# A change to a kernel

A Trainium2 kernel in raw Bass. Each change is traced through the code before it is run; then its result is given, and at the end why.

## The inputs

From the reference program:

~~~python
D_MODEL = 1024
BATCH = 1
SEQ = 1024
DEPTH = 1
DEC_BATCH = 1
DEC_SEQ = 64
PAST_LEN = 1024
CHUNK = 64
NORM_EPS = 1e-6
LOG_FLOOR = 1e-30
HG_HEADS = 4
HG_DK = 128
HG_DV = 128
HG_KW = HG_HEADS * HG_DK
HG_W = HG_HEADS * HG_DV
GLA_HEADS = 4
GLA_DK = 64
GLA_DV = 128
GLA_KW = GLA_HEADS * GLA_DK
GLA_W = GLA_HEADS * GLA_DV
GLA_GATE_RANK = 16
GLA_GATE_NORM = 16.0
IN_SPLITS = (HG_KW, HG_KW, HG_W, HG_W, GLA_KW, GLA_KW, GLA_W, GLA_W, GLA_GATE_RANK, D_MODEL, D_MODEL)
IN_COLS = sum(IN_SPLITS)
N_GROUPS = 4
EXPERTS_PER_GROUP = 8
N_EXPERTS = N_GROUPS * EXPERTS_PER_GROUP
TOPK_IN_GROUP = 2
D_EXPERT = 512
MOE_BLOCK = 128
kernel_name = 'hybrid_hgrn2_gla_hmoe_stream_step'
_drawn_inputs = setup_inputs
def setup_inputs(seed: int = 0) -> dict:
    key = jax.random.key(seed)
    ks = jax.random.split(key, 32)
    f32 = jnp.float32
    def nrm(k, shape, scale):
        return jax.random.normal(k, shape, f32) * scale
    D = D_MODEL
    return {
        'x_prompt': nrm(ks[0], (BATCH, SEQ, D), 1.0),
        'x_sample': nrm(ks[1], (DEC_BATCH, DEC_SEQ, D), 1.0),
        'c_prompt': nrm(ks[2], (BATCH, D), 1.0),
        'c_sample': nrm(ks[3], (DEC_BATCH, D), 1.0),
        'state_hgrn': nrm(ks[4], (DEPTH, DEC_BATCH, HG_HEADS, HG_DK, HG_DV), 0.5),
        'state_gla': nrm(ks[5], (DEPTH, DEC_BATCH, GLA_HEADS, GLA_DK, GLA_DV), 2.0),
        'w_ada': nrm(ks[6], (DEPTH, D, 6 * D), 0.5 * D ** -0.5),
        'b_ada': nrm(ks[7], (DEPTH, 6 * D), 0.02),
        'norm_mix': 1.0 + nrm(ks[8], (DEPTH, D), 0.02),
        'norm_ffn': 1.0 + nrm(ks[9], (DEPTH, D), 0.02),
        'w_in': nrm(ks[10], (DEPTH, D, IN_COLS), D ** -0.5),
        'hg_lb': nrm(ks[11], (DEPTH, HG_KW), 0.5),
        'hg_onorm': 1.0 + nrm(ks[12], (DEPTH, HG_DV), 0.02),
        'w_gk2': nrm(ks[13], (DEPTH, GLA_GATE_RANK, GLA_KW), GLA_GATE_RANK ** -0.5),
        'b_gk': nrm(ks[14], (DEPTH, GLA_KW), 0.1),
        'gla_onorm': 1.0 + nrm(ks[15], (DEPTH, GLA_DV), 0.02),
        'w_br_a': nrm(ks[16], (DEPTH, HG_W, D), HG_W ** -0.5),
        'w_br_b': nrm(ks[17], (DEPTH, GLA_W, D), GLA_W ** -0.5),
        'w_out': nrm(ks[18], (DEPTH, D, D), D ** -0.5),
        'w_rg': nrm(ks[19], (DEPTH, D, N_GROUPS), D ** -0.5),
        'b_rg': nrm(ks[20], (DEPTH, N_GROUPS), 0.01),
        'w_re': nrm(ks[21], (DEPTH, D, N_EXPERTS), D ** -0.5),
        'b_re': nrm(ks[22], (DEPTH, N_EXPERTS), 0.01),
        'w_e_gate': nrm(ks[23], (DEPTH, N_EXPERTS, D, D_EXPERT), D ** -0.5),
        'w_e_up': nrm(ks[24], (DEPTH, N_EXPERTS, D, D_EXPERT), D ** -0.5),
        'w_e_down': nrm(ks[25], (DEPTH, N_EXPERTS, D_EXPERT, D), D_EXPERT ** -0.5),
        'norm_final': 1.0 + nrm(ks[26], (D,), 0.02),
    }
def setup_inputs(seed=0):
    import zlib
    import numpy as np
    out = dict(_drawn_inputs(seed))
    spreads = {}
    factors = {'state_hgrn': 8.0,
     'norm_ffn': 5.388,
     'hg_onorm': 8.0,
     'gla_onorm': 8.0,
     'b_rg': 8.0,
     'b_re': 8.0,
     'norm_final': 2.776}
    for name, (base, spread) in spreads.items():
        noise = np.random.default_rng([zlib.crc32(name.encode()), seed]).standard_normal(out[name].shape)
        drawn = base * np.exp(spread * noise) if base else spread * noise
        out[name] = __import__('jax').numpy.asarray(drawn.astype(out[name].dtype))
    for name, factor in factors.items():
        out[name] = (out[name] * factor).astype(out[name].dtype)
    return out
~~~

## The kernel

This version passes the check below. Parts that the changes do not touch are left out, as marked.

~~~python
from contextlib import ExitStack
from dataclasses import dataclass
from typing import Callable
import numpy as np
import concourse.bass as bass
from concourse import mybir
F32 = mybir.dt.float32
F32R = mybir.dt.float32r
BF16 = mybir.dt.bfloat16
I32 = mybir.dt.int32
U32 = mybir.dt.uint32
ALU = mybir.AluOpType
ACT = mybir.ActivationFunctionType
AX = mybir.AxisListType
P = 128
D = 1024
KD = D // P
# ... lines 18 to 20 left out
NT = T_PROMPT // P
TILES = [(i * P, P) for i in range(NT)] + [(T_PROMPT, T_SAMPLE)]
COLS = [(0, 364), (364, 364), (728, 360)]
# ... lines 24 to 31 left out
HALVES = (64, 32, 16, 8, 4, 2, 1)
# ... lines 33 to 47 left out
class Stage:
# ... lines 49 to 55 left out
    def sb(self, name, shape, dtype=F32, side="left"):
        self.starts[name] = -(-self.nc.sbuf_base // 32) * 32
        return self.ctx.enter_context(self.nc.sbuf_tensor(f"{self.name}_{name}", shape, dtype, side=side))
    def keep_clear(self, start, size):
        at = -(-self.nc.sbuf_base // 32) * 32
        assert at <= start
        self.sb(f"clear{start}", [P, (start + size - at) // 4])
    def over(self, name, other, start, shape, dtype=F32):
        return self.nc.alloc_sbuf_tensor_at(f"{self.name}_{name}", shape, dtype, offset=self.starts[other] + start)
    def psum(self, name, shape, dtype=F32):
        return self.ctx.enter_context(self.nc.psum_tensor(f"{self.name}_psum_{name}", shape, dtype))
    def sem(self, name):
        s = self.nc.alloc_semaphore(f"{self.name}_{name}")
        self.sems.append(s)
        return s
    def soft_sem(self, name):
        s = self.nc.alloc_semaphore(f"{self.name}_{name}")
        self.soft.append(s)
        return s
    def block(self):
# ... lines 76 to 89 left out
class Conditioning:
    loads: Callable
# ... lines 92 to 106 left out
def condition(nc, a, s, h, h_hi, h_lo, ident, eps, spaces):
# ... lines 108 to 114 left out
    w = [s.over(f"ada{j}", "k0", 16384 * i, [P, KD, AC]) for i, j in enumerate((0, 2, 1, 3))]
# ... lines 116 to 124 left out
    c_cols, stat, scale, shift = spaces["c_cols"], spaces["stat"], spaces["scale"], spaces["shift"]
# ... lines 126 to 128 left out
    p_ada = [spaces["p_tok"][:, P:2 * P], spaces["p_u"][:, 0:P]]
    ORDER = [0, 2, 1, 3]
    place = {j: i for i, j in enumerate(ORDER)}
# ... lines 132 to 141 left out
    w_ada = a["w_ada"].rearrange("l (k p) c -> p (l k) c", p=P)
# ... lines 143 to 149 left out
    def load_ada(sp, j):
        sp.dma_start(w[j][:, :, :], w_ada[:, :, j * AC:(j + 1) * AC]).then_inc(ada_in[j], 16)
    def loads(sp):
# ... lines 153 to 180 left out
        c0, n = COLS[c]
# ... lines 182 to 238 left out
    def affine(act, part, blocks=(0, HK)):
        half, c = divmod(part, len(COLS))
# ... lines 241 to 251 left out
        V = nc.vector
# ... lines 253 to 255 left out
        V.scalar_tensor_tensor(out=q[3], in0=q[0], scalar=EPS, in1=q[2], op0=ALU.add, op1=ALU.mult).then_inc(rstd_dve, 1)
        dve.wait_ge(rstd_dve, 3 * i + 1)
        V.scalar_tensor_tensor(out=q[4], in0=q[3], scalar=-0.5, in1=q[2], op0=ALU.mult, op1=ALU.mult).then_inc(rstd_dve, 1)
        dve.wait_ge(rstd_dve, 3 * i + 2)
        V.scalar_tensor_tensor(out=q[5], in0=q[4], scalar=1.5, in1=q[2], op0=ALU.add, op1=ALU.mult).then_inc(rstd_dve, 1)
# ... lines 261 to 270 left out
    def keep_ada(dve, j):
        dve.wait_ge(ada_done, place[j] + 1)
        if j == ORDER[0]:
            dve.wait_ge(bias_in, 64)
        for r in range(4):
            rr = slice(32 * r, 32 * r + 2)
            m = nc.vector.tensor_tensor(mod[rr, j, :], p_ada[place[j] % 2][rr, :], mod[rr, j, :], ALU.add)
        m.then_inc(ada_kept, 1)
    def set_affine(dve, half):
        dve.wait_ge(mod_turned, half + 1)
        ks = slice(half * (KD // 2), (half + 1) * (KD // 2))
# ... lines 282 to 286 left out
    def prepare(dve):
        V = nc.vector
        dve.wait_ge(c_act, 3)
        V.scalar_tensor_tensor(out=c_tmp[:, :], in0=small[0:2 * KD, :], scalar=0.0, in1=c_tmp[:, :],
                               op0=ALU.min, op1=ALU.subtract).then_inc(c_dve, 1)
# ... lines 292 to 294 left out
        V.tensor_copy(c_cols[:, :, :], p_small[:, 0:2 * KD].rearrange("p (g k) -> p k g", g=2)).then_inc(c_ready, 1)
# ... lines 296 to 334 left out
        c0, n = COLS[c]
# ... lines 336 to 338 left out
    def ada(pe, j):
        pe.wait_ge(ada_in[j], 16)
        if place[j] >= 2:
            pe.wait_ge(ada_kept, place[j] - 1)
            pe.wait_ge(affine_ready, 1)
        for k in range(KD):
            for r in range(4):
                m = nc.tensor.matmul(p_ada[place[j] % 2][32 * r:32 * r + 2, :], c_cols[:, k, :],
# ... lines 347 to 375 left out
    return Conditioning(loads=loads, more_loads=more_loads, last_rows=last_rows, full_rows=full_rows, set_up=set_up, round_channels=round_channels, normalise=normalise,
                        prepare=prepare, keep_ada=keep_ada, set_affine=set_affine, low_channels=low_channels,
                        turn_rows=turn_rows, turn=turn, ada=ada, turn_mod=turn_mod, sems=[turned_act, turned_dve, lo_done, sumsq])
def mixers(nc, a, h, h_hi, h_lo, m_hi, m_lo, merged, ident, mod_d, mix_d, gate_d, outs, consts, ahead):
    UNITS = [("gla", 0), ("gla", 1), ("hg", 0), ("hg", 1), ("hg", 2), ("hg", 3)]
    NU, NC = len(UNITS), len(COLS)
    SUB = [2 if kind == "gla" else 1 for kind, _ in UNITS]
    NS = [(NT + 1) * n for n in SUB]
    HG = [kind == "hg" for kind, _ in UNITS]
    NX = [4 if kind == "gla" else 2 for kind, _ in UNITS]
    AX_ = [2 if kind == "gla" else 1 for kind, _ in UNITS]
    def total(per, u):
        return sum(per[:u])
    N_HG = [total([int(x) for x in HG], u) for u in range(NU + 1)]
    J0, H0, G0 = ([total(per, u) for u in range(NU + 1)] for per in (NS, SUB, NX))
    N_GLA = [u - N_HG[u] for u in range(NU + 1)]
    def column(u, name):
# ... lines 393 to 396 left out
        base.update({f"x{n}": GATE_B + n * P + 3 * i * P for n in range(4)})
        return base[name] + i * P
    def first(u):
        return ["z"] if HG[u] else ["logit", "k"]
    def middle(u):
        if HG[u]:
            return ["q", "x0", "g0", "v0"]
        return ["q"] + [f"x{n}" for n in range(AX_[u])] + [f"v{n}" for n in range(SUB[u])] + [f"g{n}" for n in range(SUB[u])]
    def filling(u):
        groups = []
        if u + 1 < NU:
# ... lines 408 to 410 left out
    def filled(u, j):
        groups = filling(u)
        if u + 1 == NU:
            return [g for some in groups[j:j + 1] for g in some]
        now = groups[-(-len(groups) * j // NS[u]):-(-len(groups) * (j + 1) // NS[u])]
        return [g for some in now for g in some]
    order = [((0, name), c) for name in first(0)[::-1] for c in range(NC)]
    for u_ in range(NU):
        order += [((u_, name), c) for name in middle(u_) for c in range(NC)] + [g for some in filling(u_) for g in some]
    loads = [b for b, c in order if c == 0 and b[1] != "logit"]
    place = {g: i for i, g in enumerate(order)}
    load_no = {b: i for i, b in enumerate(loads)}
    def filled_by(u, name):
        of = u if name[0] == "x" else u + 1
        return next(j for j in range(NS[u]) if ((of, name), NC - 1) in filled(u, j))
    masks, eps = consts["masks"], consts["eps"]
    with Stage(nc, "x") as s:
# ... lines 428 to 447 left out
        late_mod = s.sb("late_mod", [P, KD, P])
        spaces = {"c_cols": s.sb("c_cols", [P, KD, 2]), "scale": s.sb("scale", [P, KD, 2]), "shift": s.sb("shift", [P, KD, 2]),
                  "stat": s.sb("stat", [P, 6, NT + 1]), "norm_cols": s.sb("norm_cols", [P, KD])}
        late = [s.over(f"late_{name}", name, 0, [P, 2, 512]) for name in ("v1", "g1", "lr")]
# ... lines 452 to 454 left out
        gates = [(v[1], g[1])] + [(t1, tg) if i % 2 else (x[0], x[1]) for i in range(1, KD)]
        p_proj, p_sc = ahead["p_m"][:, 0:2, :], ahead["p_m"][:, 2:4, :]
        p_diag, p_far = p_sc[:, :, 0:NSB * SB], p_sc[:, :, 512 - P:512]
        p_tok, p_o, p_u = s.psum("tok", [P, 512]), s.psum("o", [P, 2, 512]), s.psum("u", [P, 512])
# ... lines 459 to 461 left out
        proj_done, proj_kept = s.sem("proj_done"), s.sem("proj_kept")
# ... lines 463 to 467 left out
        gate_out = [s.sem(f"gate_out{i}") for i in range(2)]
# ... lines 469 to 471 left out
        o_done, o_kept, u_done, state_ready = s.sem("o_done"), s.sem("o_kept"), s.sem("u_done"), s.sem("state_ready")
        state_zero, state_in, state_out = s.sem("state_zero"), s.sem("state_in"), s.sem("state_out")
        o_sq, ms_done, rstd_ln, rstd_done = s.sem("o_sq"), s.sem("ms_done"), s.sem("rstd_ln"), s.sem("rstd_done")
        o_scaled, o_ready, o_out = s.sem("o_scaled"), s.sem("o_ready"), [s.sem(f"o_out{i}") for i in range(2)]
        land_in, mix_hi_done, mix_lo_done = [s.sem(f"land_in{i}") for i in range(2)], s.sem("mix_hi_done"), s.sem("mix_lo_done")
        last_exp, last_scaled, last_ready, last_hi, last_lo = (
            s.sem("last_exp"), s.sem("last_scaled"), s.sem("last_ready"), s.sem("last_hi"), s.sem("last_lo"))
        gate_in = [s.sem(f"gate_in{i}") for i in range(2)]
        a_done, b_done_m, a_gated, b_gated, piece_done = (
            s.sem("a_done"), s.sem("b_done_m"), s.sem("a_gated"), s.sem("b_gated"), s.sem("piece_done"))
        m_hi_done, m_lo_done = s.sem("m_hi_done"), s.sem("m_lo_done")
        late_in, late_bias, late_done, late_kept, late_out = (
            [s.sem(f"late_in{i}") for i in range(3)], s.sem("late_bias"), s.sem("late_done"), s.sem("late_kept"), s.sem("late_out"))
        consts_in = s.sem("consts_in")
        spaces.update(p_o=p_o, p_sc=p_sc, p_tok=p_tok, p_u=p_u)
        cond = condition(nc, a, s, h, h_hi, h_lo, ident, eps, spaces)
        turned_act, turned_dve, chan_low, squares = cond.sems
        c_cols = spaces["c_cols"]
        block = s.block()
# ... lines 491 to 502 stand in the diff
        NB, LAST, MIX_ROWS = KD // 2, HG_HEADS - 1, [4, 5, 6, 7, 0, 1, 2]
        bank_a, bank_b = [p_sc[:, 0], p_sc[:, 1], p_o[:, 1]], [p_proj[:, 0], p_proj[:, 1], p_o[:, 0]]
        starts = {kind: a[name].rearrange("l b h k v -> (l b h k) v") for kind, name in (("hg", "state_hgrn"), ("gla", "state_gla"))}
        def kept(u, name):
            return (place[(u, name), NC - 1] + 1)
        def own_rows(u):
            return [slice(sub * (P // SUB[u]), (sub + 1) * (P // SUB[u])) for sub in range(SUB[u])]
        def out_landed(u, sub):
# ... lines 511 to 516 stand in the diff
            cond.last_rows(sp)
            cond.more_loads(sp)
            sp.dma_start(lr_w[:, :, :], w_cols[:, :, LR:LR + RANK]).then_inc(lr_in, 16)
# ... lines 520 to 522 left out
            for n, (u, name) in list(enumerate(loads))[1:]:
# ... lines 524 to 527 left out
                if n == 1:
                    sp.dma_start(consts["shapes"], a["shapes"][:, 0:NMASK + P + 4 * (NT + 1)]).then_inc(consts_in, 16)
                    sp.dma_start(consts["onorm_hg"], a["hg_onorm"].rearrange("l v -> v l")).then_inc(consts_in, 16)
# ... lines 531 to 544 stand in the diff
                for half in range(2):
                    sp.dma_start(w[:, n % 2, half * NB:(half + 1) * NB], w_branch[half][:, :, i * P:(i + 1) * P]).then_inc(w_in[n % 2], 16)
            def gate_rows(i):
                for half in range(2):
# ... lines 549 to 565 stand in the diff
            gate_rows(1)
            sp.wait_ge(gate_out[1], 16 * (G0[NU] // 2))
            gate_rows(2)
            for i in range(3, KD):
                branch_weights(i)
                sp.wait_ge(piece_done, (i - 1) * NC)
                gate_rows(i)
                if i == 3:
                    sp.wait_ge(o_kept, J0[NU])
                    sp.wait_ge(state_ready, NU * (NT + 1))
                    sp.wait_ge(state_out, 16 * 2 * H0[NU])
# ... lines 577 to 581 left out
            sp.wait_ge(late_out, 64)
        @block.gpsimd
        def _(pool):
# ... lines 585 to 587 left out
            for n in range(len(loads)):
                reach(pool, w_in[n % 2], 16 * (n // 2 + 1))
                if n >= 2:
                    reach(pool, proj_done, place[loads[n - 2], NC - 1] + 1)
# ... lines 592 to 601 left out
            def branch_high(i):
                n = len(loads) + i
                pool.wait_ge(w_in[n % 2], 16 * (len(loads) // 2 + 2 * (i // 2 + 1)))
                if i < 2:
                    pool.wait_ge(proj_done, place[loads[n - 2], NC - 1] + 1)
# ... lines 607 to 611 left out
            for n, row in enumerate(MIX_ROWS):
# ... lines 613 to 616 left out
        @block.tensor
        def _(pe):
            def project(u, name, c):
                c0, n = COLS[c]
                e = place[(u, name), c]
                reach(pe, proj_kept, e - 1)
                if name == "logit":
                    i = UNITS[u][1]
                    nc.tensor.matmul(p_proj[:, e % 2, 0:n], gk2[:, i * P:(i + 1) * P], lr[:, c0:c0 + n],
                                     start=True, stop=True).then_inc(proj_done, 1)
                    return
                i = load_no[u, name]
                if c == 0:
                    reach(pe, w_lo_done, i + 1)
                for k_ in range(KD):
# ... lines 632 to 648 stand in the diff
                reach(pe, tok_kept, u * (NT + 1) + i)
                nc.tensor.transpose(p_tok[0:n, 0:P], ke[:, t0:t0 + n], ident[:, :])
                for sub in range(SUB[u]):
                    m = nc.tensor.transpose(p_tok[0:n, (1 + sub) * P:(2 + sub) * P], v[sub][:, t0:t0 + n], ident[:, :])
                m.then_inc(tok_turned, 1)
            def scores(u, j):
                i, sub = divmod(j, SUB[u])
                t0, n = TILES[i]
                ch = slice(sub * (P // SUB[u]), (sub + 1) * (P // SUB[u]))
# ... lines 658 to 663 left out
                for i_, l in enumerate([None] + list(range(2, NL))):
                    for b0 in range(0, n, SB):
                        block_pair(p_diag[b0:b0 + SB, j % 2, i_ * SB:(i_ + 1) * SB], l, t0 + b0, t0 + b0, SB)
# ... lines 667 to 672 left out
            def outputs(u, j):
                i, sub = divmod(j, SUB[u])
                t0, n = TILES[i]
                ch = slice(sub * (P // SUB[u]), (sub + 1) * (P // SUB[u]))
                po = p_o[:, j % 2, 0:n]
                vt = tok[:, i % 2, 1 + sub, :]
                if sub == 0:
# ... lines 680 to 682 left out
                    reach(pe, state_ready, u * (NT + 1) + i)
                reach(pe, o_kept, J0[u] + j - 1)
                reach(pe, sc_ready, J0[u] + j + 1)
                if i:
                    nc.tensor.matmul(po, state[:, i % 2 if i < NT else 2, sub, :], qe[:, t0:t0 + n], start=True, stop=False)
                rows = slice(0, n)
                nc.tensor.matmul(po, vt[rows, :], sc[rows, j % 2, 0:n], start=(i == 0), stop=True).then_inc(o_done, 1)
                if sub == SUB[u] - 1:
                    nc.tensor.matmul(p_u[:, 0:SUB[u] * DV], tok[0:n, i % 2, 0, :],
                                     tok[0:n, i % 2, 1:1 + SUB[u], :].rearrange("p a c -> p (a c)"),
                                     start=True, stop=True).then_inc(u_done, 1)
            def mean_square(u, sub, c):
                c0, n = COLS[c]
# ... lines 696 to 698 left out
            def last_square(c):
                c0, n = COLS[c]
                u = NU - 1
# ... lines 702 to 707 stand in the diff
            def branch_product(i, row, c, out, start, stop):
                c0, n = COLS[c]
                slot = (len(loads) + i) % 2
                return split_matmul(nc, out[:, 0:n], (w_hi[:, slot, row, :], w_lo[:, slot, row, :]),
                                    (h_hi[:, row, c0:c0 + n], h_lo[:, row, c0:c0 + n]), start, stop)
            def branch_b(i, c):
                pe.wait_ge(w_lo_done, len(loads) + i + 1)
# ... lines 715 to 718 left out
                else:
                    pe.wait_ge(o_kept, J0[NU])
# ... lines 721 to 725 left out
            def branch_a(i, c, rows):
                if i:
                    pe.wait_ge(a_gated, (i - 1) * NC + c + 1)
                elif c < 2:
                    pe.wait_ge(sc_ready, J0[NU])
# ... lines 731 to 738 left out
            def first_block(half, c):
# ... lines 740 to 746 left out
                if half:
                    m.then_inc(proj_done, 1)
# ... lines 749 to 780 left out
            for c in range(NC):
                pe.wait_ge(lr_kept, c + 1)
                project(0, "logit", c)
            for u in range(NU):
# ... lines 785 to 791 stand in the diff
                            mean_square(u - 1, 0, 2)
                        if u and SUB[u - 1] == 2 and not HG[u] and n_ == 2:
                            mean_square(u - 1, 1, c)
                        if u and SUB[u - 1] == 2 and HG[u] and (n_ == 2 and c > 0 or n_ == 3 and c == 0):
# ... lines 796 to 801 stand in the diff
                turn(u, 0)
                for j in range(NS[u]):
                    if j + 1 < NS[u]:
                        if (j + 1) % SUB[u] == 0:
                            turn(u, (j + 1) // SUB[u])
# ... lines 807 to 812 stand in the diff
            branch_b(0, 0)
            branch_b(0, 1)
# ... lines 815 to 829 left out
            for t, (bank, gated) in enumerate(((p_proj, b_gated), (p_sc, a_gated))):
                pe.wait_ge(gated, (KD - 1) * NC + 2)
                for half in range(2):
                    cols = slice(512 * half, 512 * half + 512)
                    split_matmul(nc, bank[:, half, :], (m_hi[:, 0, t * P:(t + 1) * P], m_lo[:, 0, t * P:(t + 1) * P]),
                                 (ahead["first"][0][:, 0, cols], ahead["first"][0][:, 1, cols]), True, False)
        @block.scalar
        def _(act):
            nc.scalar.preload_act_table_set("natural_log_exp_and_others")
            def keep(u, name, c):
                c0, n = COLS[c]
                e = place[(u, name), c]
                if name[0] == "x" and c == 0:
                    xi = G0[u] + int(name[1])
                    reach(act, gate_out[xi % 2], 16 * (xi // 2))
                if name[0] == "v" and c == 0:
                    reach(act, o_out[int(name[1])], out_landed(u, int(name[1])))
                if name[0] == "g" and c == 0 and u:
                    reach(act, o_ready, H0[u - 1] + 1 if name == "g0" else H0[u])
                reach(act, proj_done, e + 1)
                bank = p_sc[:, 0] if (u, name, c) == (0, "k", 2) else p_proj[:, e % 2]
                dst = {"z": k[u % 2], "k": k[u % 2], "q": q, "logit": b, "v0": v[0], "v1": v[1], "g0": g[0], "g1": g[1]}.get(name)
                if dst is None:
                    dst = x[xi_of(u, name) % 2]
                if name == "logit":
# ... lines 855 to 860 left out
            def xi_of(u, name):
                return G0[u] + int(name[1])
# ... lines 863 to 901 left out
            def temp_free(u, xs, gs):
                reach(act, x_dve, G0[u] + xs)
                reach(act, g_dve, 2 * (H0[u] + gs))
            def gate_x_part(u, n_, part):
                xi = G0[u] + n_
# ... lines 907 to 913 left out
            def gate_x_out(u, n_):
                xi = G0[u] + n_
# ... lines 916 to 919 left out
                act.dma_start(gate_d[2 * i + n_ if HG[u] else KD + 4 * i + n_], x[xi % 2][:, :]).then_inc(gate_out[xi % 2], 16)
# ... lines 921 to 931 left out
            def keep_output(u, j):
                i, sub = divmod(j, SUB[u])
# ... lines 934 to 942 left out
            def square(u, sub):
                reach(act, o_kept, J0[u + 1])
                reach(act, b_done, (NT + 1) * min(u + 2, NU))
# ... lines 946 to 954 left out
            def output_out(u, sub):
                kind, i = UNITS[u]
                reach(act, o_ready, H0[u] + sub + 1)
                act.dma_start(mix_d[i if HG[u] else HG_HEADS + 2 * i + sub], v[sub][:, :]).then_inc(o_out[sub], 16)
            def states_out(u):
                kind, i = UNITS[u]
                prompt, sample = outs[kind]
                for dst, slot, last in ((prompt, 0, NT), (sample, 1, NT + 1)):
                    reach(act, state_ready, u * (NT + 1) + last)
                    for sub, ch in enumerate(own_rows(u)):
# ... lines 965 to 968 left out
            for c, (c0, n) in enumerate(COLS):
# ... lines 970 to 975 left out
            for c in range(NC):
                keep(0, "logit", c)
            for part in range(3):
                decay_part(0, part)
            for u in range(NU):
# ... lines 981 to 1041 left out
                else:
# ... lines 1043 to 1049 left out
                    rest = middle(u)[2:]
                    for n_, name in enumerate(rest):
# ... lines 1052 to 1075 left out
                reach(act, state_ready, u * (NT + 1))
                act.wait_ge(state_zero, 1)
                for sub, ch in enumerate(own_rows(u)):
                    act.dma_start(state[ch, 2, sub, :], starts[kind][i * P + ch.start:i * P + ch.stop, :]).then_inc(state_in, 16)
                keep_tok(u, 0)
                for j in range(NS[u]):
# ... lines 1082 to 1085 left out
                    for (of, name), c in filled(u, j):
# ... lines 1087 to 1091 left out
                    if u + 1 == NU and 6 <= j < 9:
                        gate_x_part(u, NX[u] - 1, j - 6)
                    if u + 1 < NU and 0 <= j - filled_by(u, first(u + 1)[0]) < 3:
# ... lines 1095 to 1101 left out
            u = NU - 1
            square(u, 0)
            for c, (c0, n) in enumerate(COLS):
                act.wait_ge(ms_done, H0[u] * NC + c + 1)
                nc.scalar.activation(t1[:, c0:c0 + n], (p_u if c == 1 else p_tok)[:, 0:n], ACT.Ln, bias=eps[:, :]).then_inc(rstd_ln, 1)
                act.wait_ge(rstd_ln, H0[u] * NC + c + 1)
                nc.scalar.activation(t1[:, c0:c0 + n], t1[:, c0:c0 + n], ACT.Exp, scale=-0.5).then_inc(last_exp, 1)
            for c, (c0, n) in enumerate(COLS):
# ... lines 1110 to 1113 left out
            for i in range(KD):
                for c, (c0, n) in enumerate(COLS):
# ... lines 1116 to 1121 left out
                if i + 2 == KD:
                    act.wait_ge(w_lo_done, len(loads) + KD)
# ... lines 1124 to 1126 left out
            reach(act, state_out, 16 * 2 * H0[NU])
        @block.vector
        def _(dve):
# ... lines 1130 to 1149 left out
            def level_diff(u, l):
                h = HALVES[l]
                bb, m = halves(b, h)
                ll, _ = halves(lev[:, l], h)
# ... lines 1154 to 1170 left out
            def level_keys(u, l):
                ll, _ = halves(lev[:, l], HALVES[l])
                kk, _ = halves(k[u % 2], HALVES[l])
                reach(dve, lev_exp, u * NL + l + 1)
                V.tensor_tensor(ll[:, :, 0, :], ll[:, :, 0, :], kk[:, :, 0, :], ALU.mult).then_inc(lev_half, 1)
            def level_queries(u, l):
                ll, _ = halves(lev[:, l], HALVES[l])
                qq, _ = halves(q, HALVES[l])
# ... lines 1179 to 1184 left out
            def gate_x(u, n_):
                xi = G0[u] + n_
# ... lines 1187 to 1204 left out
            def mask(u, j):
                i, sub = divmod(j, SUB[u])
# ... lines 1207 to 1219 left out
            def advance(u, j):
                i, sub = divmod(j, SUB[u])
# ... lines 1222 to 1226 left out
                reach(dve, state_ready, u * (NT + 1) + i)
                if i == NT:
                    reach(dve, state_in, 16 * H0[u + 1])
                for s_, ch in enumerate(own_rows(u)):
                    new = V.scalar_tensor_tensor(out=state[ch, to, s_, :], in0=state[ch, of, s_, :], scalar=eb_last[ch, u % 2, i:i + 1],
                                                 in1=p_u[ch, s_ * DV:(s_ + 1) * DV], op0=ALU.mult, op1=ALU.add)
                new.then_inc(state_ready, 1)
            low_no = 0
            def next_low():
                nonlocal low_no
                n = low_no
                if n == len(loads) + KD:
# ... lines 1239 to 1246 left out
            def last_output(c):
                c0, n = COLS[c]
                u = NU - 1
                part = v[0][:, c0:c0 + n]
                dve.wait_ge(last_exp, c + 1)
                dve.wait_ge(o_kept, J0[NU])
# ... lines 1253 to 1262 left out
            def gate_b(i, c):
                c0, n = COLS[c]
                dve.wait_ge(b_done_m, i * NC + c + 1)
                V.tensor_tensor(merged[:, i, c0:c0 + n], gates[i][1][:, c0:c0 + n], bank_b[c][:, 0:n], ALU.mult).then_inc(b_gated, 1)
            def gate_a(i, c):
# ... lines 1268 to 1270 left out
                V.tensor_tensor(part, gates[i][0][:, c0:c0 + n], bank_a[c][:, 0:n], ALU.mult).then_inc(a_gated, 1)
                dve.wait_ge(a_gated, i * NC + c + 1)
                V.tensor_tensor(merged[:, i, c0:c0 + n], merged[:, i, c0:c0 + n], part, ALU.add).then_inc(piece_done, 1)
            def merged_low(i, c0, n):
# ... lines 1275 to 1289 stand in the diff
            cond.full_rows(dve)
            dve.wait_ge(squares, NT + 1)
            next_low()
            dve.wait_ge(filled_in, 2)
# ... lines 1294 to 1304 left out
            for u in range(NU):
# ... lines 1306 to 1356 left out
                    gate_g_scale(u, 0)
                else:
                    next_low()
# ... lines 1360 to 1372 stand in the diff
                    if j == 3:
                        gate_g(u, SUB[u] - 1)
                    if j == 5:
                        gate_g_scale(u, SUB[u] - 1)
                    if u + 1 < NU:
# ... lines 1378 to 1383 left out
                if u + 1 < NU:
# ... lines 1385 to 1390 left out
            last_output(2)
            last_low(1)
            last_low(2)
            next_low()
            gate_x(NU - 1, NX[NU - 1] - 1)
            for i in range(KD):
                dve.wait_ge(gate_in[i % 2], 32 * (i // 2 + 1))
                for c in range(NC):
                    gate_b(i, c)
                if i:
                    merged_low(i - 1, 0, T)
                if i + 1 == KD:
                    for k_ in range(2):
# ... lines 1404 to 1413 left out
def rstd_newton(V, eng, q, done, n0):
    V.tensor_scalar(q[:, 3:4], q[:, 0:1], EPS, q[:, 2:3], ALU.add, ALU.mult).then_inc(done, 1)
    reach(eng, done, n0 + 1)
    V.tensor_scalar(q[:, 4:5], q[:, 3:4], q[:, 2:3], -0.5, ALU.mult, ALU.mult).then_inc(done, 1)
    reach(eng, done, n0 + 2)
    V.tensor_scalar(q[:, 5:6], q[:, 4:5], 1.5, q[:, 2:3], ALU.add, ALU.mult).then_inc(done, 1)
    reach(eng, done, n0 + 3)
# ... lines 1421 to 1434 left out
def out_router(nc, a, mod_d, x2_d, h2_d, m_hi, m_lo, ident, consts, route, early, ahead):
    NTT, SPAN = NT + 1, 32
    eid, pos, wts, m_all = route["eid"], route["pos"], route["wts"], route["m_all"]
    with Stage(nc, "o") as s:
# ... lines 1439 to 1445 left out
        at = s.sb("at", [P, 2, 2, P], BF16)
# ... lines 1447 to 1450 left out
        rows.update({(0, i): s.sb(f"rows0{i}", [P, D]) for i in range(3)})
# ... lines 1452 to 1462 left out
        gate_in, rows_in, rows_scaled, small_in, ready = s.sem("gate_in"), s.sem("rows_in"), s.sem("rows_scaled"), s.sem("small_in"), s.sem("ready")
# ... lines 1464 to 1479 left out
        gmax, gsum, group, best, first, second, ratio, den, g8 = (scratch(NTT, 1) for _ in range(9))
        gap, cand_g, one_g = (scratch(NTT, 4) for _ in range(3))
        picked = scratch(NTT * 4, 8).rearrange("p (t g) e -> p t g e", g=4)
        sel, below, cand, one_e = (scratch(NTT, 8) for _ in range(4))
# ... lines 1484 to 1488 left out
        def sync(sp):
# ... lines 1490 to 1494 left out
            def mod_rows(g, i):
                sp.dma_start(rows[g, i][:, :], mod_d[g:g + 1, PARTS[i] * D:(PARTS[i] + 1) * D].partition_broadcast(P)).then_inc(rows_in, 16)
            sp.dma_start(rows[0, 0][:, :], mod_d[0:1, PARTS[0] * D:(PARTS[0] + 1) * D].partition_broadcast(P)).then_inc(gate_in, 16)
# ... lines 1498 to 1502 left out
            for g, i in ROW_ORDER[1:]:
                mod_rows(g, i)
# ... lines 1505 to 1579 left out
        def vector(dve):
# ... lines 1581 to 1680 left out
            def place(t):
# ... lines 1682 to 1684 left out
                for k in range(2):
                    V.tensor_scalar(at[0:n, t % 2, k, :], consts["slots"][0:n, :], pos[0:n, t, k:k + 1], None, ALU.is_equal)
# ... lines 1687 to 1699 left out
            dve.wait_ge(gate_in, 16)
            first_end = BATCHES[0][1]
            for t in range(NTT):
                if t == NT:
                    find_ranks(0)
                    place(0)
                    place(1)
                residual(t)
                if t == NT:
                    place(2)
                    place(3)
                norm(t)
                if t == NT:
                    place(4)
                    place(5)
# ... lines 1715 to 1724 left out
            for i in range(first_end, NTT):
                place(i)
# ... lines 1727 to 1738 left out
        def tensor(pe):
# ... lines 1740 to 1787 left out
            def table(t, b):
# ... lines 1789 to 1791 left out
                for k in range(2):
                    m = nc.tensor.matmul(p_r[:, 384:384 + 2 * NE], at[0:n, t % 2, k, :], digits[0:n, t % 2, k].rearrange("p a e -> p (a e)"),
# ... lines 1794 to 1821 left out
F = 512
CAP = 128
RING = 8
NOVER = 2 * T // (CAP + 1)
# ... lines 1826 to 1832 left out
def half_rows(part, half):
    n = KD // 2 if part != "d" else F // P // 2
    return slice(half * n, (half + 1) * n)
# ... lines 1836 to 1840 left out
def experts(nc, a, mod_d, x2_d, outs, consts, route, table_d, h2_d, y_d, ident, early, router):
    N, KF, HALF = CAP, F // P, 512
    order = weight_order()
    place = {m: i for i, m in enumerate(order)}
    with Stage(nc, "e") as s:
# ... lines 1846 to 1855 left out
        p_g, p_u, p_h = s.psum("g", [P, F]), s.psum("u", [P, F]), s.psum("h", [P, KF, N])
        p_c = s.psum("c", [P, 512])
        NTT = NT + 1
# ... lines 1859 to 1868 left out
        before, owner = s.sb("before", [1, NOVER, NE]), s.sb("owner", [1, NOVER])
        whole = NSLOT // P * P
        filled, counted, placed, slots_ready, emptied, tabled, valued = (
            s.sem("filled"), s.sem("counted"), s.sem("placed"), s.sem("slots_ready"), s.soft_sem("emptied"), s.soft_sem("tabled"),
            s.sem("valued"))
        x_in, y_out = ([s.soft_sem(f"{x}{i}") for i in range(2)] for x in ("x_in", "y_out"))
        hi_done, lo_done = ({m: s.sem(f"{m}_{x}_done") for m in "gud"} for x in ("hi", "lo"))
# ... lines 1876 to 1917 left out
        block = s.block()
# ... lines 1919 to 1928 left out
        def staged(part, e, half):
            return weight_rows(w[place[part, e, half] % RING], part)
        @block.sync
        def _(sp):
            router.sync(sp)
            for i, (part, e, half) in enumerate(order):
                if i < RING:
                    continue
# ... lines 1937 to 1971 left out
        @block.gpsimd
        def _(pool):
# ... lines 1974 to 2059 left out
        @block.scalar
        def _(act):
            router.scalar(act)
            def high(part, e, halves=(0, 1)):
                for half in halves:
                    i = place[part, e, half]
# ... lines 2066 to 2071 left out
            def x_high(e):
                if e == 0:
                    for half in range(2):
                        ks = slice(half * KD // 2, (half + 1) * KD // 2)
# ... lines 2076 to 2161 left out
        def _(dve):
# ... lines 2163 to 2170 left out
            V.memset(ones_b[:, :], 1.0).then_inc(filled, 1)
            V.memset(ones[:, :], 1.0).then_inc(filled, 1)
# ... lines 2173 to 2192 left out
            def hidden(e):
# ... lines 2194 to 2203 left out
                V.tensor_tensor(hid[:, :], hid[:, :], p_u[0:N, :], ALU.mult).then_inc(hid_done, 1)
# ... lines 2205 to 2207 left out
            def list_overflow(part):
# ... lines 2209 to 2213 left out
                if part == 1:
                    dve.wait_ge(filled, 2)
# ... lines 2216 to 2262 left out
            with dve.If(n > 0):
                dve.wait_ge(v_tbl_in, landed(1))
                V.tensor_scalar(v_src[:, :], v_tbl[:, :], 1, None, ALU.logical_shift_right).then_inc(v_src_ready, 1)
                with dve.Fori(0, n) as e:
# ... lines 2267 to 2273 left out
                    V.tensor_tensor(v_act[:, :], v_act[:, :], p_u[:, :], ALU.mult).then_inc(v_hid_ready, 1)
# ... lines 2275 to 2304 left out
            done = 0
            for i, (ta, tb) in enumerate(GROUPS):
                for t in range(done, min(tb + 1, NTT)):
                    mixed(t)
                done = min(tb + 1, NTT)
                normed(i)
        @block.tensor
        def _(pe):
# ... lines 2313 to 2321 left out
            def gate_up(e):
                reach(pe, x_lo_done, e + 2 if e else 1)
                for part, p, done in (("g", p_g, g_done), ("u", p_u, u_done)):
# ... lines 2325 to 2333 left out
                    m.then_inc(done, 1)
# ... lines 2335 to 2378 left out
            pe.wait_ge(filled, 2)
# ... lines 2380 to 2391 left out
            with pe.If(n > 0):
                pe.wait_ge(v_cleared, after(1))
                pe.wait_ge(y_kept, NE)
                with pe.Fori(0, n) as e:
# ... lines 2396 to 2402 left out
                    for w_, p, into, done in ((v_wg, p_g, v_w_in[0], v_g_done), (v_wu, p_u, v_w_in[1], v_u_done)):
# ... lines 2404 to 2409 left out
                        m.then_inc(done, 1)
# ... lines 2411 to 2445 left out
def program(nc, a, outs, scratch):
    with Stage(nc, "all") as s:
# ... lines 2448 to 2455 left out
        NTT = NT + 1
# ... lines 2457 to 2507 left out
~~~

## The check

Each version is built for the chip and then run in the instruction-level simulator with its race detector on. The run must end, and the outputs must be finite and agree with the reference within bounds. A version can fail by a data race, a semaphore race, a deadlock, NaN or inf, wrong values, a read of memory that it has not written, or a refusal by the build. The simulator fills memory that was never written with NaN and refuses most reads of bytes that still belong to an earlier tile.

## Change 1, to the kernel above

~~~diff
--- before.py
+++ after.py
@@ -491,12 +491,13 @@
         w_ada = a["w_ada"].rearrange("l (k p) c -> p (l k) c", p=P)
         late_bias_rows = a["b_ada"].rearrange("l (j r c) -> l j r c", r=4, c=P)
         mod_rows = mod_d.rearrange("g (j r c) -> g j r c", r=4, c=P)
-        LATE_FIRST, LATE_CHUNKS = 2 * D // 512, {3: (0, 3), 4: (3, 6), 5: (6, 8)}
-        late_at = {}
-        for u_, (ja, jb) in LATE_CHUNKS.items():
-            points = [(u_, name, c) for name in middle(u_)[:3] for c in range(NC)]
-            for i_, p in enumerate(range(4 * ja, 4 * jb)):
-                late_at.setdefault(points[len(points) * i_ // (4 * (jb - ja))], []).append(p)
+        LATE_FIRST, LATE_PIECES = 2 * D // 512, 32
+        late_at = [(2, -1), (2, 0), (2, 2), (2, 4), (2, 6), (3, -1), (3, 0), (3, 2), (3, 4), (3, 6),
+                   (4, -1), (4, 2), (4, 4), (4, 6), (5, 2), (5, 4)]
+        def late_load(p):
+            u, j = late_at[p // 2]
+            done = [(u, middle(u)[-1])] + [block for j_ in range(j) for block, c in filled(u, j_)]
+            return load_no[done[-1]] + 1
         w_cols = a["w_in"].rearrange("l (k p) c -> p (l k) c", p=P)
         w_branch = [a[name].rearrange("l (k p) c -> p (l k) c", p=P) for name in ("w_br_a", "w_br_b")]
         w_out = a["w_out"].rearrange("l (k p) c -> p (l k) c", p=P)
@@ -511,6 +512,14 @@
             return 16 * (sum(1 for n in SUB[:u] if n > sub))
         @block.sync
         def _(sp):
+            def late_piece(p):
+                if p == 0:
+                    sp.wait_ge(o_out[1], out_landed(NU, 1))
+                    sp.wait_ge(proj_done, place[(1, "logit"), NC - 1] + 1)
+                if p >= 3:
+                    sp.wait_ge(late_done, p - 2)
+                c0, k0 = (LATE_FIRST + p // 4) * 512, 2 * (p % 4)
+                sp.dma_start(late[p % 3][:, :, :], w_ada[:, k0:k0 + 2, c0:c0 + 512]).then_inc(late_in[p % 3], 16)
             cond.loads(sp)
             col = column(*loads[0])
             sp.dma_start(w[:, 0], w_cols[:, :, col:col + P]).then_inc(w_in[0], 16)
@@ -531,14 +540,9 @@
                     sp.dma_start(consts["onorm_gla"], a["gla_onorm"].rearrange("l v -> v l")).then_inc(consts_in, 16)
                     for r in range(4):
                         sp.dma_start(late_mod[32 * r:32 * r + 2], late_bias_rows[:, LATE_FIRST:, r, :].partition_broadcast(2)).then_inc(late_bias, 16)
-                for p in [p for c in range(NC) for p in late_at.get((*loads[n - 1], c), ())] if n else ():
-                    if p == 0:
-                        sp.wait_ge(o_out[1], out_landed(NU, 1))
-                        sp.wait_ge(proj_done, place[(1, "logit"), NC - 1] + 1)
-                    if p >= 3:
-                        sp.wait_ge(late_done, p - 2)
-                    c0, k0 = (LATE_FIRST + p // 4) * 512, 2 * (p % 4)
-                    sp.dma_start(late[p % 3][:, :, :], w_ada[:, k0:k0 + 2, c0:c0 + 512]).then_inc(late_in[p % 3], 16)
+                for p in range(LATE_PIECES):
+                    if late_load(p) == n:
+                        late_piece(p)
             def branch_weights(i):
                 n = len(loads) + i
                 sp.wait_ge(w_lo_done, n - 1)
@@ -549,17 +553,20 @@
                     sp.dma_start(gates[i][half][:, :], gate_d[i + half * KD]).then_inc(gate_in[i % 2], 16)
             branch_weights(0)
             branch_weights(1)
-            sp.wait_ge(gate_out[0], 16 * (G0[NU] // 2))
-            sp.wait_ge(gate_out[1], 16 * (G0[NU] // 2 - 1))
-            sp.wait_ge(late_done, 4 * LATE_CHUNKS[NU - 1][1])
-            gate_rows(0)
-            sp.wait_ge(late_kept, len(LATE_CHUNKS))
-            for r in range(4):
-                sp.dma_start(mod_rows[:, LATE_FIRST:, r, :], late_mod[32 * r:32 * r + 2]).then_inc(late_out, 16)
+            for p in range(LATE_PIECES):
+                if late_load(p) == len(loads):
+                    late_piece(p)
             sp.wait_ge(proj_done, len(order))
             sp.wait_ge(o_out[0], out_landed(NU - 1, 0))
             for n, row in enumerate(MIX_ROWS):
                 sp.dma_start(land[:, row, :], mix_d[row]).then_inc(land_in[n // NB], 16)
+            sp.wait_ge(gate_out[0], 16 * (G0[NU] // 2))
+            sp.wait_ge(gate_out[1], 16 * (G0[NU] // 2 - 1))
+            sp.wait_ge(late_done, LATE_PIECES)
+            gate_rows(0)
+            sp.wait_ge(late_kept, LATE_PIECES // 2)
+            for r in range(4):
+                sp.dma_start(mod_rows[:, LATE_FIRST:, r, :], late_mod[32 * r:32 * r + 2]).then_inc(late_out, 16)
             branch_weights(2)
             sp.wait_ge(last_scaled, NC)
             sp.wait_ge(x_dve, G0[NU])
@@ -632,17 +639,22 @@
                     m = split_matmul(nc, p_proj[:, e % 2, 0:n], (w_hi[:, i % 2, k_, :], w_lo[:, i % 2, k_, :]),
                                      (h_hi[:, k_, c0:c0 + n], h_lo[:, k_, c0:c0 + n]), k_ == 0, k_ == KD - 1)
                 m.then_inc(proj_done, 1)
-            def late_ada(u, name, c):
-                for p in late_at.get((u, name, c), ()):
-                    j, q_ = divmod(p, 4)
-                    at = (1 + j - LATE_CHUNKS[u][0]) * P
+            def late_ada(u, j):
+                if (u, j) not in late_at:
+                    return
+                at_no = late_at.index((u, j))
+                at = (1 + at_no % 3) * P
+                if at_no == 0:
+                    pe.wait_ge(state_ready, u * (NT + 1))
+                if at_no >= 3:
+                    pe.wait_ge(late_kept, at_no - 2)
+                for p in (2 * at_no, 2 * at_no + 1):
+                    q_ = p % 4
                     pe.wait_ge(late_in[p % 3], 16 * (p // 3 + 1))
-                    if p == 4 * LATE_CHUNKS[u][0]:
-                        pe.wait_ge(state_ready, u * (NT + 1))
                     for i in range(2):
                         for r in range(4):
                             m = nc.tensor.matmul(p_u[32 * r:32 * r + 2, at:at + P], c_cols[:, 2 * q_ + i, :],
-                                                 late[p % 3][:, i, r * P:(r + 1) * P], start=(p % 4 == 0 and i == 0), stop=(p % 4 == 3 and i == 1))
+                                                 late[p % 3][:, i, r * P:(r + 1) * P], start=(p % 2 == 0 and i == 0), stop=(p % 2 == 1 and i == 1))
                     m.then_inc(late_done, 1)
             def turn(u, i):
                 t0, n = TILES[i]
@@ -702,6 +714,7 @@
                 pe.wait_ge(o_sq, H0[u] + 1)
                 if c == 1:
                     pe.wait_ge(state_ready, NU * (NT + 1))
+                    pe.wait_ge(late_kept, LATE_PIECES // 2)
                 if c == 2:
                     pe.wait_ge(rstd_ln, H0[u] * NC + 1)
                 nc.tensor.matmul((p_u if c == 1 else p_tok)[:, 0:n], mean[:, :], t1[:, c0:c0 + n], start=True, stop=True).then_inc(ms_done, 1)
@@ -785,7 +798,6 @@
                 for n_, name in enumerate(middle(u)):
                     for c in range(NC):
                         project(u, name, c)
-                        late_ada(u, name, c)
                         if u and n_ == 0 and c > 0:
                             mean_square(u - 1, 0, c - 1)
                         if u and n_ == 1 and c == 0:
@@ -796,6 +808,7 @@
                             mean_square(u - 1, 1, (c - 1) % NC)
                 reach(pe, lev_ready, (u + 1) * NL)
                 scores(u, 0)
+                late_ada(u, -1)
                 reach(pe, ends_ready, 2 * u + 2)
                 pe.wait_ge(proj_kept, kept(u, f"v{SUB[u] - 1}"))
                 reach(pe, rstd_ln, H0[u] * NC)
@@ -807,6 +820,7 @@
                     for ahead_ in (1, 2):
                         if j % 2 == 0 and j + ahead_ < NS[u]:
                             scores(u, j + ahead_)
+                    late_ada(u, j)
                     for (of, name), c in filled(u, j):
                         project(of, name, c)
                     outputs(u, j)
@@ -1275,15 +1289,19 @@
                 dve.wait_ge(m_hi_done, i + 1 if n == T else i + 1 + [x for x, _ in COLS].index(c0))
                 V.tensor_tensor(m_lo[:, i, c0:c0 + n], merged[:, i, c0:c0 + n], m_hi[:, i, c0:c0 + n].bitcast(F32),
                                 ALU.subtract).then_inc(m_lo_done, 1)
-            def keep_late(u):
-                ja, jb = LATE_CHUNKS[u]
-                dve.wait_ge(late_bias, 64)
-                dve.wait_ge(late_done, 4 * jb)
-                for j in range(ja, jb):
-                    at = (1 + j - ja) * P
-                    for r in range(4):
-                        rr = slice(32 * r, 32 * r + 2)
-                        m = V.tensor_tensor(late_mod[rr, j, :], p_u[rr, at:at + P], late_mod[rr, j, :], ALU.add)
+            def keep_late(u, j):
+                if (u, j) not in late_at:
+                    return
+                at_no = late_at.index((u, j))
+                at = (1 + at_no % 3) * P
+                if at_no == 0:
+                    dve.wait_ge(late_bias, 64)
+                dve.wait_ge(late_done, 2 * at_no + 2)
+                if at_no % 2:
+                    dve.wait_ge(late_kept, at_no)
+                for r in range(4):
+                    rr = slice(32 * r, 32 * r + 2)
+                    m = V.tensor_tensor(late_mod[rr, at_no // 2, :], p_u[rr, at:at + P], late_mod[rr, at_no // 2, :], ALU.add)
                 m.then_inc(late_kept, 1)
             cond.prepare(dve)
             next_low()
@@ -1360,13 +1378,14 @@
                 if u:
                     reach(dve, state_out, 16 * 2 * H0[u])
                     V.memset(state[:, 0, :, :], 0.0).then_inc(state_zero, 1)
-                if u in LATE_CHUNKS:
-                    keep_late(u)
                 mask(u, 0)
                 for j in range(NS[u]):
                     if j + 1 < NS[u]:
                         mask(u, j + 1)
                     advance(u, j)
+                    if j == 0:
+                        keep_late(u, -1)
+                    keep_late(u, j)
                     for (of, name), c in filled(u, j - 1) if j else []:
                         if c == 0 and name != "logit":
                             next_low()
~~~

### Trace

1. Hunks in order.
- H1: `late_at` becomes 16 points (u, j) of two pieces each; new `late_load`.
- H2, H3: `late_piece` loads `late[p % 3]` (waits `o_out[1]`, `proj_done`, `late_done`) after load n == `late_load(p)`.
- H4: pieces with `late_load == len(loads)` follow `branch_weights(1)`; `gate_rows(0)` and the `late_mod` store move behind the `land` loads.
- H5: `late_ada(u, j)` writes `p_u[32r:32r+2, at:at+P]`; new `late_kept` wait; one group per two pieces.
- H6: `last_square(1)` waits `late_kept` 16.
- H7 to H9: `late_ada` moves from `middle` to after `scores(u, 0)` and into the j loop.
- H10, H11: `keep_late(u, j)` reads `p_u`, adds into `late_mod`, runs after `advance`.

2. Numbers. NT = 8, so NS = 9 for units 2 to 5. `advance(u, i)` brings `state_ready` to 9u+i+1. Point at_no uses columns 128, 256 or 384 onward, at most 512. Pieces 0 to 31 give c0 = (4 + p//4)·512, last end 6144 = 6D. All in bounds.

3. Values. Point 0 holds pieces 0, 1 (k rows 0 to 3 of chunk 0), point 1 pieces 2, 3 (rows 4 to 7). Each starts a group at `p % 2 == 0 and i == 0`, once per quadrant r, and both add into `late_mod[rr, 0]`. Point 15 adds into index 7. The read-modify-write of one row by two points is ordered by `if at_no % 2: dve.wait_ge(late_kept, at_no)`. The sum covers all eight k rows plus the bias. The Trainium skill, "PSUM — Partial Sum Buffer", states that a start clears written-bits over the bank, not data. A late group is issued whole, between state matmuls that carry `start=True, stop=True`, so no open group loses its bits.

4. The buffer over `lr`. Piece 0 waits for `proj_done` of `(1, "logit")`. Is that met before SP needs to go on? Piece 0 follows load `load_no[(2,"v0")] + 1`, and the logit block is in `first(1)`, projected during unit 0. `o_out[1]` for unit 1 depends on when ACT calls `output_out(1, 1)`; those lines are left out. Slot reuse closes on `sp.wait_ge(late_done, p - 2)`.

5. Deadlock between SP and PE. `late_load` for (u, -1) and (u, 0) is the load after `middle(u)[-1]`, as `range(j)` is empty. Pieces 0 to 3 therefore follow one load. Piece 3 waits `late_done` 1, raised in `late_ada(2, -1)`, which comes after `middle(2)`, the `lev_ready` wait and `scores(2, 0)`, and waits `state_ready` 18. Point (2, 2) follows the load after the last block filled at j = 0, 1, and piece 5 waits `late_done` 3, raised at j = 0. SP thus never holds back a weight block that PE projects before the point it waits on. The SP waits inside the load loop and `filling` are left out. For the tail, (5, 2) and (5, 4) load no later than `len(loads)`; piece 31 waits `late_done` 29, raised in point 14, whose pieces were issued earlier. No cycle appears in the printed lines.

6. PE against DVE waits. `pe.wait_ge(late_kept, at_no - 2)`: point 3 at (2, 4) needs `keep_late(2, -1)`, run after `advance(2, 0)`. Point 6 at (3, 0) needs 4 = `keep_late(2, 4)`. Point 7 at (3, 2) needs 5 = `keep_late(2, 6)`. Point 8 at (3, 4) needs `keep_late(3, -1)`, after `advance(3, 0)`. Each is earlier in DVE order than anything that needs that PE point, so all are satisfiable. This orders reuse of the same columns only.

7. The bank. `p_u` is `[P, 512]` fp32, 2 KiB per partition, one bank. Writers on PE in the loops of units 2 to 5: the state matmul into `p_u[:, 0:DV]` on all 128 partitions, and the late matmuls on all four quadrants. Readers on DVE there: `advance` with `in1=p_u[ch, 0:DV]`, and `keep_late` on all four quadrants. The same PSUM page states that a PE write and a DVE read on one bank × quadrant collide even at disjoint columns, so guards must go by bank. In the old code the late matmuls ran in `middle(u)` after `state_ready` 9u, and `keep_late(u)` ran before `mask(u, 0)`, whose `sc_ready` gates `outputs(u, 0)`.

8. Late write against `advance`. Take u = 2, j = 2. PE order: `outputs(2, 1)` (state matmul, `u_done`), `turn`, `scores(2, 3)`, `scores(2, 4)`, `late_ada(2, 2)`, `outputs(2, 2)`. DVE runs `advance(2, 1)`, reading `p_u`, after that state matmul. `late_ada` for at_no 2 waits only on `late_in`: the `state_ready` wait is under `at_no == 0`, the `late_kept` wait under `at_no >= 3`. `state_ready` 20 is first awaited in `outputs(2, 2)`, after the late write. Do the waits of `scores` close it? They are left out, but to reuse slot `j % 2` `scores(2, 4)` need only require `mask(2, 2)`, which reads the scores last held there; DVE issues `mask(2, 2)` before `advance(2, 1)`. Does `late_in` close it? Piece 5 waits `late_done` 3, a PE event of j = 0. The late write at columns 384:512 and the read at 0:128 are unordered in the printed lines.

9. `keep_late` against the next state matmul. DVE at j = 0: `advance(2, 0)` raises `state_ready` 19, then `keep_late(2, -1)` and `keep_late(2, 0)` read columns 128:384. PE `outputs(2, 1)` waits `state_ready` 19, `o_kept`, and `sc_ready` J0+2, which belongs to `mask(2, 1)`, issued before `advance(2, 0)`. None of these follows `keep_late`. The state matmul then writes `p_u[:, 0:128]` on all quadrants while `keep_late` may be reading. The increment of `advance(2, 0)` releases the state matmul while DVE goes on from `advance(2, 0)` to `keep_late`, so the overlap is structural. It recurs at every point up to (5, 4). This pair is met before the pair of step 8.

10. The first write of a unit. `late_ada(3, -1)` (at_no 5) waits `late_kept` 3 and has no `state_ready` 27 wait, which the old code had per unit. `reach(pe, lev_ready, ...)` precedes it and comes from DVE work of the new unit; whether it follows `advance(2, 8)` depends on lines left out. `mean_square` and its bank are also left out.

11. Tail. `last_square(1)` overwrites `p_u[:, 0:364]`, closed by the new `late_kept` 16 wait. `gate_rows(0)` overwrites `v[1]`, `g[1]` after `late_done` 32. The `late_mod` store waits `late_kept` 16. The `land` loads lose the `gate_out`, `late_done` and `late_kept` waits and keep `proj_done` and `o_out[0]`. Rows 5 and 7 of `mix_d` come through `o_out[1]`, awaited in piece 0, which is still issued earlier. What `land` overlays is left out.

12. Semaphores and operands. `late_in[s]` has one DMA in flight per slot through the `late_done` wait; `late_kept` and `late_done` each have one producer. Operands are the old ones: one PSUM input, one SBUF input on matching partitions. No space is added.

13. Weighing. Values, bounds and printed waits hold. Byte-level reuse of `p_u` is ordered, but the same-bank pairs of steps 9 and 8 (PE write, DVE read, disjoint columns, shared quadrants) have no ordering line. No deadlock is found ahead of them. The forecast is a data race, a PSUM bank conflict on `p_u` in unit 2, first between `keep_late(2, -1)` and the state matmul of `outputs(2, 1)`.

Verdict before the run: it fails with a data race (chance of passing: 22 in 100).

### Result

The version failed with a data race.

~~~text
PsumBankConflict: PSUM bank conflict (core 0): PE WRITE(x_psum_u) and the earlier DVE READ(x_psum_u) both use PSUM bank 7, partitions 0-31, and nothing orders them: the earlier instruction is DVE instruction #456 and engine PE is only synchronized with DVE instructions through #451.
Prior Instruction I-10214 : DVE TensorTensor wait:S[x_late_kept]>=1 out=[dt.float32@x_late_mod_set:[[1024, 2], [1, 128]]] in=[dt.float32@x_psum_u_set+256:[[512, 2], [1, 128]], dt.float32@x_late_mod_set:[[1024, 2], [1, 128]]] op=AluOpType.add 
Current Instruction I-4310 :  PE Matmult out=[dt.float32@x_psum_u_set:[[512, 128], [1, 128]]] in=[dt.float32@x_tok_set+512:[[768, 128], [1, 128]], dt.float32@x_tok_set+384:[[768, 128], [1, 128]]] start_tensor_calc=True stop_tensor_calc=True tile_size=(128, 128) tile_position=(0, 0)  update:S[x_u_done]++1
~~~

## Trying a fix

Step 9 found it: DVE #456 is `keep_late(2, 0)`, reading `x_psum_u` at +256 after `late_kept` 1; the PE matmul is the one of `outputs(2, 1)`. PE is synchronized only through #451. A repair must order both PE writers of the bank after earlier DVE reads, closing steps 8 and 10 too.

~~~diff
--- before.py
+++ after.py
@@ -499,4 +499,6 @@
             done = [(u, middle(u)[-1])] + [block for j_ in range(j) for block, c in filled(u, j_)]
             return load_no[done[-1]] + 1
+        def late_before(u, j):
+            return sum(1 for point in late_at if point < (u, j if j > 0 else -1))
         w_cols = a["w_in"].rearrange("l (k p) c -> p (l k) c", p=P)
         w_branch = [a[name].rearrange("l (k p) c -> p (l k) c", p=P) for name in ("w_br_a", "w_br_b")]
@@ -645,8 +647,6 @@
                 at_no = late_at.index((u, j))
                 at = (1 + at_no % 3) * P
-                if at_no == 0:
-                    pe.wait_ge(state_ready, u * (NT + 1))
-                if at_no >= 3:
-                    pe.wait_ge(late_kept, at_no - 2)
+                reach(pe, state_ready, u * (NT + 1) + max(j, 0))
+                reach(pe, late_kept, late_before(u, j))
                 for p in (2 * at_no, 2 * at_no + 1):
                     q_ = p % 4
@@ -701,4 +701,5 @@
                 nc.tensor.matmul(po, vt[rows, :], sc[rows, j % 2, 0:n], start=(i == 0), stop=True).then_inc(o_done, 1)
                 if sub == SUB[u] - 1:
+                    reach(pe, late_kept, late_before(u, j))
                     nc.tensor.matmul(p_u[:, 0:SUB[u] * DV], tok[0:n, i % 2, 0, :],
                                      tok[0:n, i % 2, 1:1 + SUB[u], :].rearrange("p a c -> p (a c)"),
~~~

Every late write now follows the preceding `advance` and the keeps already due; every state matmul follows the keeps of earlier trips. At j = 0 the count leaves out point (u, -1), whose keep needs `u_done` of that same trip, so no cycle arises. The awaited DVE work depends only on earlier PE work in the printed lines. The remaining risk is a deadlock through left-out waits, or a hidden race around `land` or `mean_square`; a pass is likelier. Chance of passing: 77 in 100.

The patched version failed with a semaphore race.

~~~text
SemaphoreRace: SP (I-304) increments semaphore 169:x_gate_in0 from 32 to 48 and is not ordered after DVE (I-11121)'s wait for it >= 32, which can be met by SP (I-289) (incremented it to 16), SP (I-290) (incremented it to 32) and also by SP (I-290) (incremented it to 32) and this update: on hardware the wait may pass after either.
~~~

### A second try, on top of the first

The first fault is gone; a second one, which it hid, now shows. `gate_in[0]` gets 32 from the two DMAs of `gate_rows(0)`, SP I-289 and I-290, and the DVE wait for 32 precedes `gate_b(0, c)`. SP I-304 is the first DMA of `gate_rows(2)`, taking it from 32 to 48. Before it SP waits for `x_dve`, which `gate_x` raises ahead of that DVE wait; `piece_done` comes only from i = 3. So it follows neither the wait nor, now, both counted increments. The change moved `gate_rows(0)` behind the `land` loads; formerly their completion, reaching SP through `last_scaled` or `x_dve`, likely implied its completion. A repair can supply that order. A wait in SP for 32 directly before `gate_rows(2)` keeps the new load order. `gate_rows(3)` onward follow `piece_done`, so they need nothing.

~~~diff
--- before.py
+++ after.py
@@ -575,4 +575,5 @@
             gate_rows(1)
             sp.wait_ge(gate_out[1], 16 * (G0[NU] // 2))
+            sp.wait_ge(gate_in[0], 32)
             gate_rows(2)
             for i in range(3, KD):
~~~

The increment to 48 now comes after a wait that needs both increments to 32, so it is ordered after everything the DVE wait counts. The two awaited DMAs were issued earlier by SP and depend on nothing later, so no deadlock arises. Counts stay 32 per pair. What remains is another order that the old place of `gate_rows(0)` gave to left-out consumers; a pass is likelier than that. Chance of passing: 83 in 100.

The patched version passed the check.

The run confirms that the two patches together close both faults in the simulator; the patched version was not run on a chip. They cure both: each wait supplies an order that was missing. The overlap of state matmuls with earlier late reads is given up, and `gate_rows(2)` also waits for `gate_rows(0)` to land. How the old load order protected `gate_in[0]` was a guess at left-out lines. No hunk was run alone.

## Why change 1 failed

The rule, from the Trainium skill, "PSUM — Partial Sum Buffer": two engines on one bank × quadrant must be ordered even at disjoint columns. In the original kernel `keep_late(u)` ran before `mask(u, 0)`, ahead of the `sc_ready` wait in `outputs`, and the late matmuls came in `middle(u)` behind `state_ready` 9u. The change put `keep_late` behind `advance`, so the `state_ready` wait in the next `outputs` did not cover its reads. By that page an overlap on a chip raises `PSUM_COLLISION` and mostly gives the reader wrong data (not run).

The second fault has its own rule. An increment that a wait for at least a count did not count is safe when it is ordered after the wait, or after the increments that the wait counted. The new SP wait for `gate_in[0]` supplies the second order. The original kernel issued `gate_rows(0)` ahead of the `land` loads; how that order reached SP rests on left-out lines.

The trace in hindsight. Step 9 decided the first fault. Step 13 named `keep_late(2, -1)` and the message reports `keep_late(2, 0)`, which step 9 also listed; both come after DVE #451, so neither was ordered. Step 8's pair was not reported; the patched version closes it with the `state_ready` wait in `late_ada`, which also covers step 10's doubt (27 for unit 3).

The semaphore race was hidden behind the first fault. Step 11 followed what the `land` loads lost by the reordering, but not what later increments of `gate_in[0]` lost, and step 12 checked `late_in`, `late_kept` and `late_done` only. Step 13's statement that the printed waits hold was false for the DVE wait on `gate_in[0]`. Steps 4, 5, 7, 8, 9, 10 and 11 leaned on left-out lines, among them SP's loop waits, `filling`, the waits of `scores`, the increment in `mask`, the overlay of `land`.

To carry over. When a PSUM read or matmul write is moved into a loop that already uses other columns of the same bank, list every access of that bank by TensorE, VectorE and ScalarE per trip, and find a semaphore wait, or a chain of them, that orders each pair on different engines that shares a quadrant; waits on column reuse alone are not enough. When DMAs are reordered, check too that each later increment of their semaphores is still ordered after the wait or after the increments it counts.
